# Four-layer transformer forward pass: attention, MLP, RWKV/convolution hybrids, FFN and MoE

A Trainium2 kernel in Tile, and a series of changes to it. Each change is traced through the code, then its result is given.

The kernel runs 256 tokens of width 1024 through two attention and MLP layers, then two hybrid layers, the first followed by a feed-forward block and the second by a mixture-of-experts block. `unit` loads each weight block by a DMA into `wraw` and splits it into a high and a low F32R part; `mm3` multiplies with three matmuls into PSUM, ScalarE evaluates the activations, and VectorE does the elementwise work. In `hybrid_layer` the gates and the convolution branches share the tag "tg" with 14 slots, and each gate is kept until `merge` multiplies it into a branch output. A tile takes a slot of its tag at its first write and returns it after its last access; all semaphores are derived from the recorded reads and writes of the tiles.

## The inputs

The reference program's inputs, by name, type and shape:

~~~text
x: float32 [1, 256, 1024]
attn_norm: float32 [2, 1024]
w_in: float32 [2, 1024, 5376]
qn_a: float32 [2, 64]
kn_a: float32 [2, 64]
qn_b: float32 [2, 64]
kn_b: float32 [2, 64]
sinks: float32 [2, 8]
qn_c: float32 [2, 32]
kn_c: float32 [2, 32]
lam_q1: float32 [2, 32]
lam_k1: float32 [2, 32]
lam_q2: float32 [2, 32]
lam_k2: float32 [2, 32]
subln: float32 [2, 64]
w_pa: float32 [2, 256, 1024]
w_pb: float32 [2, 512, 1024]
w_pc: float32 [2, 256, 1024]
w_out: float32 [2, 1024, 1024]
mlp_norm: float32 [2, 1024]
w_up: float32 [2, 1024, 5632]
conv_w: float32 [2, 3, 5632]
conv_b: float32 [2, 5632]
w_down: float32 [2, 2816, 1024]
w_in_2: float32 [2, 1024, 6144]
rwkv_mu_2: float32 [2, 1792]
rwkv_w0_2: float32 [2, 512]
rwkv_w2_2: float32 [2, 64, 512]
rwkv_a0_2: float32 [2, 512]
rwkv_a2_2: float32 [2, 64, 512]
rwkv_g2_2: float32 [2, 128, 512]
rwkv_k_k_2: float32 [2, 512]
rwkv_k_a_2: float32 [2, 512]
rwkv_r_k_2: float32 [2, 8, 64]
rwkv_ln_g_2: float32 [2, 512]
rwkv_ln_b_2: float32 [2, 512]
rwkv_w_o_2: float32 [2, 512, 1024]
conf_dw_2: float32 [2, 31, 256]
conf_dw_b_2: float32 [2, 256]
conf_ln_g_2: float32 [2, 256]
conf_ln_b_2: float32 [2, 256]
conf_w_o_2: float32 [2, 256, 1024]
short_dw_2: float32 [2, 3, 256]
short_w_o_2: float32 [2, 256, 1024]
w_out_2: float32 [2, 1024, 1024]
ln1_g_2: float32 [2, 1024]
ln1_b_2: float32 [2, 1024]
ffn_w_gate_2: float32 [1, 1024, 2816]
ffn_w_up_2: float32 [1, 1024, 2816]
ffn_w_down_2: float32 [1, 2816, 1024]
moe_router_2: float32 [1, 1024, 8]
moe_w_gate_2: float32 [1, 8, 1024, 2816]
moe_w_up_2: float32 [1, 8, 1024, 2816]
moe_w_down_2: float32 [1, 8, 2816, 1024]
ln2_g_2: float32 [2, 1024]
ln2_b_2: float32 [2, 1024]
~~~

## The kernel

This version passes the check below. Parts that the changes do not touch are left out, as marked.

~~~python
import math
from contextlib import ExitStack
import numpy as np
import concourse.bass as bass
import concourse.tile as tile
from concourse import mybir
from concourse._compat import with_exitstack
F32 = mybir.dt.float32
F32R = mybir.dt.float32r
I32 = mybir.dt.int32
AF = mybir.ActivationFunctionType
ALU = mybir.AluOpType
AX = mybir.AxisListType
PSUM = bass.MemoryType.PSUM
T = 256
D = 1024
FF = 2816
NEG = -1.0e30
RAW_BUFS = 3
TG_BUFS = 4
R2_BUFS = 39
S2_BUFS = 15
B4_BUFS = 7
M2_BUFS = 13
HL_BUFS = 3
ALPHA = (2.0 * 2) ** 0.25
DECAY_C = math.exp(-0.5)
BC1 = {}
_o = 0
for _n, _s in (("qn_a", 64), ("kn_a", 64), ("qn_b", 64), ("kn_b", 64), ("qn_c", 32), ("kn_c", 32),
# ... lines 31 to 38 left out
for _n, _s in (("mu", 14), ("w0", 4), ("a0", 4), ("k_k", 4), ("k_a", 4), ("r_k", 4), ("ln_g", 4), ("ln_b", 4),
               ("dw", 62), ("dw_b", 2), ("cln_g", 2), ("cln_b", 2), ("sdw", 6)):
    COL2[_n] = (_o, _o + _s)
    _o += _s
COL2_N = _o
CST = {}
# ... lines 45 to 50 left out
CST_N = _o
def constants():
    c = np.zeros((128, CST_N), np.float32)
    def put(n, a):
        lo, hi = CST[n]
        c[:, lo:hi] = a
# ... lines 57 to 71 left out
    for b in (1, 2, 4, 8, 16, 32):
        rb, cb = s // b, t // b
        lev.append((rb % 2 == 1) & (cb == rb - 1))
    put("lev", np.concatenate(lev, 1))
    rb, cb = s, t
# ... lines 77 to 88 left out
    for dim in (64, 32):
# ... lines 90 to 92 left out
        cs, sn = np.cos(ang), np.sin(ang)
        rope.append(np.stack([np.concatenate([cs, cs], 1), np.concatenate([-sn, sn], 1)], 1))
    r = np.concatenate(rope, 2).reshape(2, 128, 2 * 96).transpose(1, 0, 2)
    return c, masks, bs.reshape(4, 256), np.ascontiguousarray(r, dtype=np.float32)
def units(w, kt, cols):
    k, n = w.shape[-2:]
    lead = w.shape[:-2]
    a = w.reshape(lead + (k // (128 * kt), kt, 128, n // cols, cols))
    nl = len(lead)
    a = a.transpose(tuple(range(nl)) + (nl + 3, nl, nl + 2, nl + 1, nl + 4))
    return np.ascontiguousarray(a).reshape(lead + (-1, 128, kt * cols))
def colvec(v):
    return np.ascontiguousarray(v.reshape(-1, 128).T)
QB_PERM = [0, 4, 1, 5, 2, 6, 3, 7]
def prep(inp):
# ... lines 108 to 122 left out
    wd = units(a["w_down"], 2, 1024)
    o["w1"] = np.concatenate(u + [g.reshape(2, 12, 128, 2048), wp, wo, wu, wd], 1)
    bc = [a[n][:, QB_PERM] if n == "sinks" else a[n] for n in BC1]
    o["bc1"] = np.concatenate(bc, 1)
# ... lines 127 to 134 left out
    g = units(wi[:, :, 3072:], 8, 256).reshape(2, 3, 4, 128, 2048).transpose(0, 2, 1, 3, 4)
    wp = units(np.concatenate([a["conf_w_o_2"], a["short_w_o_2"], a["rwkv_w_o_2"]], 1), 8, 256)
    wo = units(a["w_out_2"], 2, 1024)
    o["w2"] = np.concatenate([f, g.reshape(2, 12, 128, 2048), wp, wo], 1)
    gu = np.stack([a["ffn_w_gate_2"][0].reshape(D, 22, 128), a["ffn_w_up_2"][0].reshape(D, 22, 128)], 2)
    o["wf"] = np.concatenate([units(gu.reshape(D, 2 * FF), 8, 256), units(a["ffn_w_down_2"][0], 2, 1024)], 0)
    mg, mu_ = a["moe_w_gate_2"][0], a["moe_w_up_2"][0]
    blk = []
    for w in (mg, mu_):
        m = units(w[:, :, :2560], 4, 512).reshape(8, 5, 2, 128, 2048)
        t = units(w[:, :, 2560:], 8, 256)
        blk.append((m, t))
    main = np.stack([blk[0][0], blk[1][0]], 2).reshape(8, 20, 128, 2048)
    tail = np.concatenate([blk[0][1], blk[1][1]], 1)
# ... lines 149 to 155 left out
    for i in range(2):
        c = [colvec(a["rwkv_mu_2"][i])]
        for n in ("w0", "a0", "k_k", "k_a", "r_k", "ln_g", "ln_b"):
            c.append(colvec(a[f"rwkv_{n}_2"][i].reshape(-1)))
        c.append(a["conf_dw_2"][i].reshape(31, 2, 128).transpose(2, 1, 0).reshape(128, 62))
        for n in ("dw_b", "ln_g", "ln_b"):
            c.append(colvec(a[f"conf_{n}_2"][i]))
        c.append(a["short_dw_2"][i].reshape(3, 2, 128).transpose(2, 1, 0).reshape(128, 6))
        cols.append(np.concatenate(c, 1))
    o["col2"] = np.stack(cols)
    o["bc2"] = np.stack([a["ln1_g_2"], a["ln1_b_2"], a["ln2_g_2"], a["ln2_b_2"]], 1)
# ... lines 167 to 169 left out
class Kern:
    def __init__(self, ctx, tc, aps):
        self.tc, self.nc, self.a = tc, tc.nc, aps
        nc = self.nc
        E = ctx.enter_context
        self.cp = E(tc.tile_pool(name="cp", bufs=1))
        self.dp = E(tc.tile_pool(name="dp", bufs=1, space=bass.MemoryType.DRAM))
        self.nwp = 0
        self.mp = E(tc.tile_pool(name="mp", bufs=1))
        self.ps = E(tc.tile_pool(name="ps", bufs=1, space=PSUM))
        self.cst = self.cp.tile([128, CST_N], F32, name="cst")
        nc.gpsimd.dma_start(self.cst, aps["cst"])
        self.eps = {}
    def weights(self, ctx, raw, hl):
        self.wp = ctx.enter_context(self.tc.tile_pool(name="wp%d" % self.nwp, bufs=1))
        self.nwp += 1
        self.raw_bufs, self.hl_bufs = raw, hl
    def c(self, n):
        lo, hi = CST[n]
        return self.cst[:, lo:hi]
    def acc(self, shape, nm="acc"):
        return self.ps.tile(shape, F32, name="acc", bufs=4)
    def mmt(self, shape):
        return self.ps.tile(shape, F32, name="mm", bufs=2)
    def trt(self, shape):
        return self.ps.tile(shape, F32, name="tr", bufs=2)
    def unit(self, src, halves=(0, 1)):
        nc = self.nc
        raw = self.wp.tile([128, 2048], F32, name="wraw", bufs=self.raw_bufs)
        sl = slice(1024 * halves[0], 1024 * halves[-1] + 1024)
        nc.sync.dma_start(raw[:, sl], src[:, sl])
        hl = {}
        for n in halves:
            s = slice(1024 * n, 1024 * n + 1024)
            h = self.wp.tile([128, 1024], F32R, name="wh", bufs=self.hl_bufs)
            l = self.wp.tile([128, 1024], F32R, name="wl", bufs=self.hl_bufs)
            nc.scalar.activation(h, raw[:, s], AF.Copy)
            nc.vector.tensor_tensor(l, raw[:, s], h.bitcast(F32), op=ALU.subtract)
            hl[n] = (h, l)
        def get(c0, n):
            h, l = hl[c0 // 1024]
            c0 %= 1024
            return h[:, c0:c0 + n], l[:, c0:c0 + n]
        return get
    def mm3(self, out, st, mv, start, stop):
        nc = self.nc
        nc.tensor.matmul(out, st[0], mv[0], start=start, stop=False)
        nc.tensor.matmul(out, st[0], mv[1], start=False, stop=False)
        nc.tensor.matmul(out, st[1], mv[0], start=False, stop=stop)
    def split(self, h, l, src, scale=None):
        nc = self.nc
        if scale is None:
            nc.scalar.activation(h, src, AF.Copy)
            nc.vector.tensor_tensor(l, src, h.bitcast(F32), op=ALU.subtract)
        elif isinstance(scale, float):
            nc.scalar.activation(h, src, AF.Copy, scale=scale)
            nc.vector.scalar_tensor_tensor(l, src, scale, h.bitcast(F32), op0=ALU.mult, op1=ALU.subtract)
        else:
            nc.scalar.activation(h, src, AF.Identity, scale=scale)
            nc.vector.scalar_tensor_tensor(l, src, scale, h.bitcast(F32), op0=ALU.mult, op1=ALU.subtract)
    def rsq(self, ss, n, eps, name):
        nc = self.nc
        shp = list(ss.shape)
        big = shp[-1] > 16
        name, nb = ("big", 1) if big else (name, 2)
        v = self.mp.tile(shp, F32, name=name + "_v", bufs=nb)
        s = self.mp.tile(shp, F32, name=name + "_s", bufs=nb)
        r = self.mp.tile(shp, F32, name=name + "_r", bufs=nb)
        nc.vector.tensor_scalar(v, ss, 1.0 / n, eps, op0=ALU.mult, op1=ALU.add)
        nc.scalar.activation(s, v, AF.Sqrt)
        nc.vector.reciprocal(r, s)
        nc.vector.tensor_tensor(s, r, r, op=ALU.mult)
        nc.vector.tensor_tensor(s, s, v, op=ALU.mult)
        nc.vector.tensor_scalar(s, s, -0.5, 1.5, op0=ALU.mult, op1=ALU.add)
        nc.vector.tensor_tensor(r, r, s, op=ALU.mult)
        return r
    def transpose_x(self, src, gain=None):
        nc = self.nc
        h = self.mp.tile([128, 8, T], F32R, name="xTh", bufs=1)
        l = self.mp.tile([128, 8, T], F32R, name="xTl", bufs=1)
        for k2 in range(4):
            p = self.trt([128, 2, 2, 128])
            for k in range(2):
                for a in range(2):
                    nc.tensor.transpose(p[:, k, a, :], src[a, k2 // 2][:, (2 * (k2 % 2) + k) * 128:(2 * (k2 % 2) + k + 1) * 128],
                                        self.c("ident"))
            if gain is None:
                self.split(h[:, 2 * k2:2 * k2 + 2, :], l[:, 2 * k2:2 * k2 + 2, :], p.rearrange("p k a t -> p k (a t)"))
            else:
                for k in range(2):
                    kk = 2 * k2 + k
                    self.split(h[:, kk, :], l[:, kk, :], p[:, k].rearrange("p a t -> p (a t)"), gain[:, kk:kk + 1])
        return h, l
    def rms_T(self, x, gain):
        nc = self.nc
        s4 = self.mp.tile([128, 4], F32, name="ss4", bufs=2)
# ... lines 266 to 269 left out
        ss = self.mp.tile([128, 2], F32, name="ss", bufs=2)
# ... lines 271 to 278 left out
    def s2(self):
        return self.mp.tile([128, 512], F32, name="s2", bufs=S2_BUFS)
    def s2v(self):
        return self.s2().rearrange("p (a b) -> p a b", a=2)
    def load_x(self):
        self.x = {}
        for a in range(2):
            for h in range(2):
                self.x[a, h] = self.s2()
                self.nc.sync.dma_start(self.x[a, h], self.a["x"][a * 128:a * 128 + 128, h * 512:h * 512 + 512])
    def ws(self, out, u, xT, kts, col, cols=256, k0=0):
        for n, k in enumerate(kts):
            self.mm3(out, u(k * cols + col, 128), (xT[0][:, k0 + n], xT[1][:, k0 + n]),
                     n == 0, n == len(kts) - 1)
    def tgt(self):
        return self.gp.tile([128, 2, T], F32, name="tg", bufs=self.tg_bufs)
    def gate(self, src):
        u = self.unit(src)
        tg = self.tgt()
        p = self.mmt([128, 2, T])
        for m in range(2):
            self.ws(p[:, m], u, self.xT, range(8), m * 128)
        self.nc.scalar.activation(tg, p, AF.Tanh, scale=0.5)
        return tg
    def merge(self, m, u, yT, k0, kn, tg, acc=True):
        nc = self.nc
        p = self.trt([128, 2, T])
        for f in range(2):
            self.ws(p[:, f], u, yT, range(k0, k0 + kn), f * 128)
        nc.vector.scalar_tensor_tensor(tg, tg, 1.0, p, op0=ALU.add, op1=ALU.mult)
        if m is None:
            return tg
        nc.vector.tensor_tensor(m, m, tg, op=ALU.add)
        return m
    def w_out(self, srcs, ms):
        accs = [self.acc([128, 512]) for _ in range(4)]
        for j, s in enumerate(srcs):
            m = ms(j)
            mh, ml = self.hl_pair()
            self.split(mh, ml, m, 0.5)
            self.xs_unit(accs, self.unit(s), (mh, ml), j == 0, j == len(srcs) - 1)
        return accs
    def xs_unit(self, accs, u, xT, first, last):
        for k in range(2):
            for a in range(2):
                for hf in range(2):
                    ts = slice(a * 128, a * 128 + 128)
                    self.mm3(accs[2 * a + hf], (xT[0][:, k, ts], xT[1][:, k, ts]), u(k * 1024 + hf * 512, 512),
                             first and k == 0, last and k == 1)
    def norm_rope(self, ps, a, nh, d, ct, st, dst):
# ... lines 329 to 332 left out
        ss = self.ap_.tile([128, 16], F32, name="hss", bufs=2)
# ... lines 334 to 340 left out
        hh = nh // g
        t2 = sq
        v4 = lambda z, lo, hi: z[:, :n].rearrange("p (g h d) -> p g h d", g=g, d=d)[:, :, :, lo:hi]
        bc = lambda z, lo, hi: z[:, :, None, lo:hi].to_broadcast([128, g, hh, hi - lo])
        nc.vector.tensor_tensor(v4(dst, 0, d), v4(xn, 0, d), bc(ct, 0, d), op=ALU.mult)
        nc.vector.tensor_tensor(v4(t2, 0, d // 2), v4(xn, d // 2, d), bc(st, 0, d // 2), op=ALU.mult)
        nc.vector.tensor_tensor(v4(t2, d // 2, d), v4(xn, 0, d // 2), bc(st, d // 2, d), op=ALU.mult)
        nc.vector.tensor_tensor(dst[:, :n], dst[:, :n], t2[:, :n], op=ALU.add)
    def rope_tabs(self, bc):
        nc = self.nc
        rp = self.ap_.tile([128, 2, 2 * 96], F32, name="rope", bufs=1)
        nc.gpsimd.dma_start(rp, self.a["rope"])
        tabs = {}
        for nm, d, gl in (("a", 64, ("qn_a", "kn_a")), ("b", 64, ("qn_b",)), ("bk", 64, ("kn_b",)),
                          ("c", 32, ("qn_c", "kn_c"))):
            ct = self.ap_.tile([128, 2, len(gl), d], F32, name="ct" + nm, bufs=1)
            st = self.ap_.tile([128, 2, len(gl), d], F32, name="st" + nm, bufs=1)
            tab = rp.rearrange("p a (s e) -> p a s e", s=2)
            o = 0 if d == 64 else 64
            for gi, g in enumerate(gl):
# ... lines 361 to 369 left out
    def heads4(self, heads, masks, scale, sink=None):
        nc = self.nc
        mx = self.ap_.tile([128, 4, 2], F32, name="mx", bufs=2)
        nb = self.ap_.tile([128, 4, 2], F32, name="nb", bufs=2)
        den = self.ap_.tile([128, 4, 2], F32, name="den", bufs=2)
        r = self.ap_.tile([128, 4, 2], F32, name="rden", bufs=2)
        P = self.ap_.tile([128, 4, 384], F32, name="P", bufs=2)
        for h, (q, k) in enumerate(heads):
# ... lines 378 to 380 left out
            for t, sl in enumerate((slice(0, 128), slice(128, 384))):
                nc.vector.tensor_tensor_reduce(P[:, h, sl], s[:, sl], masks[:, sl], 1.0, NEG, op0=ALU.add, op1=ALU.max,
                                               accum_out=mx[:, h, t:t + 1])
        if sink is None:
            nc.vector.tensor_scalar(nb, mx, -scale, None, op0=ALU.mult)
        else:
            sk = sink[:, :, None].to_broadcast([128, 4, 2])
            nc.vector.scalar_tensor_tensor(nb, mx, scale, sk, op0=ALU.mult, op1=ALU.max)
            nc.vector.tensor_scalar(nb, nb, -1.0, None, op0=ALU.mult)
        for h in range(4):
            for t, sl in enumerate((slice(0, 128), slice(128, 384))):
                nc.scalar.activation(P[:, h, sl], P[:, h, sl], AF.Exp, scale=scale, bias=nb[:, h, t:t + 1],
                                     accum_out=den[:, h, t:t + 1])
        if sink is not None:
            es = self.ap_.tile([128, 4, 2], F32, name="es", bufs=2)
# ... lines 396 to 400 left out
    def pT(self, p, eng):
        nc = self.nc
        t = self.trt([128, 3, 128])
        for b in range(3):
            nc.tensor.transpose(t[:, b, :], p[:, b * 128:(b + 1) * 128], self.c("ident"))
        o = self.ap_.tile([128, 3, 128], F32, name="pT", bufs=3)
        if eng:
            nc.scalar.activation(o, t, AF.Copy)
        else:
            nc.vector.tensor_copy(o, t)
        return o
    def attn_layer(self, i):
        nc, a_ = self.nc, self.a
        w = a_["w1"]
        ctx = ExitStack()
        with ctx:
            self.weights(ctx, 3, 4)
            self.ap_ = ctx.enter_context(self.tc.tile_pool(name="ap%d" % i, bufs=1))
            self.gp, self.tg_bufs = self.ap_, 12
            col = self.ap_.tile([128, COL1_N], F32, name="col1", bufs=1)
            nc.gpsimd.dma_start(col, a_["col1"][i])
            bc = self.ap_.tile([128, BC1_N], F32, name="bc1", bufs=1)
            nc.gpsimd.dma_start(bc, a_["bc1"][i:i + 1].to_broadcast([128, BC1_N]))
            B = lambda n: bc[:, BC1[n][0]:BC1[n][1]]
            tabs = self.rope_tabs(bc)
            masks = self.ap_.tile([128, 2, 384], F32, name="masks", bufs=1)
            nc.gpsimd.dma_start(masks, a_["masks"])
            lp = self.ap_.tile([128, 2, 32], F32, name="lp", bufs=1)
            l2 = self.ap_.tile([128, 2], F32, name="l2", bufs=1)
            nlam = self.ap_.tile([128, 1], F32, name="nlam", bufs=1)
# ... lines 431 to 437 left out
            sg = self.ap_.tile([128, 64], F32, name="sg", bufs=1)
# ... lines 439 to 441 left out
            V = self.ap_.tile([128, 2, 640], F32, name="V", bufs=1)
            QA = self.ap_.tile([128, 5, T], F32, name="Q", bufs=2)
            QB = self.ap_.tile([128, 5, T], F32, name="Q", bufs=2)
            QC = self.ap_.tile([128, 5, T], F32, name="Q", bufs=2)
            def to_T(src, nb, dst, b0, a):
                p = self.trt([128, nb, 128])
                for b in range(nb):
                    nc.tensor.transpose(p[:, b], src[:, b * 128:(b + 1) * 128], self.c("ident"))
                nc.scalar.activation(dst[:, b0:b0 + nb, a * 128:(a + 1) * 128], p, AF.Copy)
            for g in range(4):
                us = [self.unit(w[i, 2 * g + kh]) for kh in range(2)]
# ... lines 453 to 478 left out
            yh = self.ap_.tile([128, 8, T], F32R, name="yTh", bufs=1)
            yl = self.ap_.tile([128, 8, T], F32R, name="yTl", bufs=1)
            self.yT = (yh, yl)
            def hd(Q, qb, kb, base, n):
                return Q[base:base + n, qb, :], Q[base:base + n, kb, :]
            def plain(heads, mk, scale, sink, vcols, kt0):
                P, r = self.heads4(heads, masks[:, mk], scale, sink)
                for t, sl in enumerate((slice(0, 128), slice(128, 384))):
                    nc.vector.tensor_tensor(P[:, :, sl], P[:, :, sl],
# ... lines 488 to 505 left out
            for hp in range(2):
                P, r = self.heads4([hd(QC, hp, 2 + hp, 32 * c, 32) for c in range(4)], masks[:, 0],
                                   32 ** -0.5, None)
                rl = self.ap_.tile([128, 4, 2], F32, name="rl", bufs=2)
# ... lines 510 to 525 left out
            ss = self.ap_.tile([128, 8], F32, name="ycs", bufs=1)
# ... lines 527 to 536 left out
            self.split(yh[:, 6:8], yl[:, 6:8], p.rearrange("p b a t -> p b (a t)"))
            tg = [[self.gate(w[i, 9 + 3 * j + b]) for b in range(3)] for j in range(4)]
            def merged(j):
                u = self.unit(w[i, 21 + j])
                m = None
                for b, (k0, kn) in enumerate(((0, 2), (2, 4), (6, 2))):
                    m = self.merge(m, u, tuple(z[:, k0:k0 + kn] for z in self.yT), k0, kn, tg[j][b])
                return m
            self.hl_pair = lambda: [self.ap_.tile([128, 2, T], F32R, name=n, bufs=1) for n in ("mh", "ml")]
            accs = self.w_out([w[i, 25 + j] for j in range(4)], merged)
            for a in range(2):
                for hf in range(2):
                    nc.vector.tensor_tensor(self.x[a, hf], self.x[a, hf], accs[2 * a + hf], op=ALU.add)
    def mlp_layer(self, i):
        nc, a_ = self.nc, self.a
        w = a_["w1"]
        ctx = ExitStack()
        self.weights(ctx, 4, 7)
        fp = ctx.enter_context(self.tc.tile_pool(name="fp%d" % i, bufs=1))
        col = fp.tile([128, COL1_N], F32, name="col1", bufs=1)
        nc.gpsimd.dma_start(col, a_["col1"][i])
        cw = col[:, COL1["conv_w"][0]:COL1["conv_w"][1]]
        cb = col[:, COL1["conv_b"][0]:COL1["conv_b"][1]]
        with ctx:
            xT = self.rms_T(self.x, col[:, COL1["mlp_norm"][0]:COL1["mlp_norm"][1]])
            accs = [self.acc([128, 512]) for _ in range(4)]
            for j in range(22):
# ... lines 564 to 568 left out
                for m in range(2):
                    f = 2 * j + m
                    nc.scalar.activation(y[:, m], p[:, m], AF.Identity, scale=cw[:, 88 + f:89 + f], bias=cb[:, f:f + 1])
                    for s in (1, 2):
                        nc.vector.scalar_tensor_tensor(y[:, m, s:], p[:, m, :T - s],
                                                       cw[:, (2 - s) * 44 + f:(2 - s) * 44 + f + 1], y[:, m, s:],
                                                       op0=ALU.mult, op1=ALU.add)
                if j % 2 == 0:
                    gt = (fp.tile([128, 2, T], F32R, name="gh", bufs=2), fp.tile([128, 2, T], F32R, name="gl", bufs=2))
# ... lines 578 to 584 left out
    def glu(self, fp, g, v, gh, gl):
        nc = self.nc
        n = g.shape[-1]
        th = fp.tile([128, n], F32, name="th", bufs=2)
        nc.scalar.activation(th, g, AF.Tanh, scale=0.5)
        nc.vector.scalar_tensor_tensor(th, th, 1.0, g, op0=ALU.add, op1=ALU.mult)
        nc.vector.scalar_tensor_tensor(th, th, 0.5, v, op0=ALU.mult, op1=ALU.mult)
        self.split(gh, gl, th)
    def fm_pair(self, u, xT):
        p = self.mmt([128, 2, T])
        for m in range(2):
            self.ws(p[:, m], u, xT, range(8), m * 128)
        return p
    def conv_fm(self, dst, src, taps, n, bias=None):
        nc = self.nc
        if bias is None:
            nc.scalar.activation(dst, src, AF.Identity, scale=taps[:, n - 1:n])
        else:
            nc.scalar.activation(dst, src, AF.Identity, scale=taps[:, n - 1:n], bias=bias)
        for s in range(1, n):
            nc.vector.scalar_tensor_tensor(dst[:, s:], src[:, :T - s], taps[:, n - 1 - s:n - s], dst[:, s:],
                                           op0=ALU.mult, op1=ALU.add)
    def hybrid_layer(self, i):
        nc, a_ = self.nc, self.a
        w = a_["w2"]
        ctx = ExitStack()
        with ctx:
            self.weights(ctx, 2, 3)
            rp = self.rp = ctx.enter_context(self.tc.tile_pool(name="rp%d" % i, bufs=1))
            self.gp, self.tg_bufs = rp, 14
            col = rp.tile([128, COL2_N], F32, name="col2", bufs=1)
            nc.gpsimd.dma_start(col, a_["col2"][i])
            C = lambda n: col[:, COL2[n][0]:COL2[n][1]]
            lora = rp.tile([128, 2, 512], F32, name="lora", bufs=1)
            nc.gpsimd.dma_start(lora, a_["lora"][i].rearrange("p (s n) -> p s n", s=2))
            bsel = rp.tile([4, 2, 128], F32, name="bsel", bufs=1)
            nc.gpsimd.dma_start(bsel, a_["bsel"].rearrange("p (f m) -> p f m", f=2))
            hc = rp.tile([128, 14 + 8 + 8 + 62 + 4], F32, name="hc", bufs=1)
            om, hw0, ha0 = hc[:, 0:14], hc[:, 14:18], hc[:, 18:22]
            hka, oka, dwh = hc[:, 22:26], hc[:, 26:30], hc[:, 30:92]
            hlg, hlb = hc[:, 92:94], hc[:, 94:96]
            V = nc.vector
# ... lines 627 to 630 left out
            V.tensor_scalar(oka, C("k_a"), -0.5, 1.0, op0=ALU.mult, op1=ALU.add)
            V.tensor_scalar(dwh, C("dw"), 0.5, None, op0=ALU.mult)
            V.tensor_scalar(hlg, C("cln_g"), 0.5, None, op0=ALU.mult)
            V.tensor_scalar(hlb, C("cln_b"), 0.5, None, op0=ALU.mult)
            rst = rp.tile([128, 512], F32, name="rst", bufs=1)
# ... lines 636 to 638 left out
            spill = self.dp.tile([128, 4, 512], F32, name="spill", bufs=1)
# ... lines 640 to 642 left out
            ytiles = lambda: (rp.tile([128, 4, T], F32R, name="yTh", bufs=1), rp.tile([128, 4, T], F32R, name="yTl", bufs=1))
            yT2 = yh, yl = ytiles()
            def shifted(p, f0, dst):
                for m in range(2):
                    f = f0 + m
                    nc.scalar.activation(dst[:, m], p[:, m], AF.Identity, scale=om[:, f:f + 1])
                    V.scalar_tensor_tensor(dst[:, m, 1:], p[:, m, :T - 1], C("mu")[:, f:f + 1], dst[:, m, 1:],
                                           op0=ALU.mult, op1=ALU.add)
            pq = self.s2v()
            shifted(self.fm_pair(self.unit(w[i, 0]), xT), 12, pq)
            nc.scalar.activation(pq[0:64, 0], pq[0:64, 0], AF.Tanh)
            nc.scalar.activation(pq[:, 1], pq[:, 1], AF.Tanh, scale=0.5)
            V.tensor_scalar(pq[:, 1], pq[:, 1], 1.0, 0.5, op0=ALU.add, op1=ALU.mult)
            finals = []
            for g in range(2):
                tl = []
                for n, f0 in ((1, 4), (2, 0), (3, 8)):
                    t = rp.tile([128, 2, T], F32, name="krv"[n - 1] + "t", bufs=1)
                    shifted(self.fm_pair(self.unit(w[i, 3 * g + n]), xT), f0 + 2 * g, t)
                    tl.append(t)
                finals.append(self.rwkv_group(g, ytiles, tl[1], tl[0], tl[2], pq, lora, bsel, rst, C, hw0, ha0, hka, oka))
            th = self.tgt()
            p = self.fm_pair(self.unit(w[i, 7]), xT)
            nc.scalar.activation(th, p, AF.Tanh, scale=0.5)
            p = self.fm_pair(self.unit(w[i, 8]), xT)
            u = self.tgt()
            V.scalar_tensor_tensor(u, th, 1.0, p, op0=ALU.add, op1=ALU.mult)
            cv = self.tgt()
            for m in range(2):
                self.conv_fm(cv[:, m], u[:, m], dwh[:, 31 * m:31 * m + 31], 31, C("dw_b")[:, m:m + 1])
            gc = self.tgt()
            nc.scalar.activation(gc, self.fm_pair(self.unit(w[i, 9]), xT), AF.Copy)
            p = self.fm_pair(self.unit(w[i, 10]), xT)
            q = self.tgt()
            V.tensor_tensor(q, gc, p, op=ALU.mult)
            sy = self.tgt()
            for m in range(2):
                self.conv_fm(sy[:, m], q[:, m], C("sdw")[:, 3 * m:3 * m + 3], 3)
            p = self.fm_pair(self.unit(w[i, 11]), xT)
            V.tensor_tensor(sy, sy, p, op=ALU.mult)
            self.split(yh[:, 2:4], yl[:, 2:4], sy)
            mu = self.trt([128, T])
            for m in range(2):
                nc.tensor.matmul(mu, self.c("ones"), cv[:, m], start=m == 0, stop=m == 1)
            d = self.tgt()
            for m in range(2):
                V.scalar_tensor_tensor(d[:, m], mu, -1.0 / 256, cv[:, m], op0=ALU.mult, op1=ALU.add)
            sq = self.tgt()
            nc.scalar.activation(sq, d, AF.Square)
            vr = self.trt([128, T])
            for m in range(2):
                nc.tensor.matmul(vr, self.c("ones"), sq[:, m], start=m == 0, stop=m == 1)
            r = self.rsq(vr, 256, 1e-5, "cf")
            V.tensor_tensor(d, d, r[:, None, :].to_broadcast([128, 2, T]), op=ALU.mult)
            th = self.tgt()
            z = self.tgt()
            for m in range(2):
                nc.scalar.activation(th[:, m], d[:, m], AF.Tanh, scale=hlg[:, m:m + 1], bias=hlb[:, m:m + 1])
                nc.scalar.activation(z[:, m], d[:, m], AF.Identity, scale=C("cln_g")[:, m:m + 1],
                                     bias=C("cln_b")[:, m:m + 1])
            V.scalar_tensor_tensor(z, th, 1.0, z, op0=ALU.add, op1=ALU.mult)
            self.split(yh[:, 0:2], yl[:, 0:2], z, 0.5)
            ms, tg0 = [], []
            for j in range(4):
                tg0.append(self.gate(w[i, 12 + 3 * j]))
                t1, t2 = [self.gate(w[i, 13 + 3 * j + b]) for b in range(2)]
                u = self.unit(w[i, 24 + j], (0,))
                m = self.merge(None, u, tuple(z[:, 0:2] for z in yT2), 0, 2, t1)
                ms.append(self.merge(m, u, tuple(z[:, 2:4] for z in yT2), 2, 2, t2))
            for fin in finals:
                fin()
            def merged(j):
                u = self.unit(w[i, 24 + j], (1,))
                return self.merge(ms[j], u, self.yT, 4, 4, tg0[j])
            self.hl_pair = lambda: [rp.tile([128, 2, T], F32R, name="m2", bufs=M2_BUFS) for n in range(2)]
            accs = self.w_out([w[i, 28 + j] for j in range(4)], merged)
            for n, k in enumerate(self.x):
                self.x[k] = self.s2()
                nc.gpsimd.dma_start(self.x[k], spill[:, n])
        self.post_ln(i, 0, accs)
    def rwkv_group(self, g, ytiles, r, k, v, pq, lora, bsel, rst, C, hw0, ha0, hka, oka):
        nc, V, rp = self.nc, self.nc.vector, self.rp
        HF = (slice(0, 64), slice(64, 128))
        fc = lambda z: z.rearrange("p f (c t) -> p (f c) t", t=64)
        big = lambda n: rp.tile([128, 8, 128], F32, name="b4", bufs=B4_BUFS)
        med = lambda n: rp.tile([128, 8, 64], F32, name="m2", bufs=M2_BUFS)
        def lo(sl, x):
            p = self.acc([128, 2, T])
            for m in range(2):
                f = 2 * g + m
                nc.tensor.matmul(p[:, m], lora[sl, x, f * 128:(f + 1) * 128], pq[sl, x], start=True, stop=True)
            return p
        F = range(2 * g, 2 * g + 2)
        p = lo(slice(0, 64), 0)
        tz = self.s2v()
        for m, f in enumerate(F):
            nc.scalar.activation(tz[:, m], p[:, m], AF.Tanh, scale=0.5, bias=hw0[:, f:f + 1])
        p = lo(slice(64, 128), 0)
        ta = self.s2v()
        for m, f in enumerate(F):
            nc.scalar.activation(ta[:, m], p[:, m], AF.Tanh, scale=0.5, bias=ha0[:, f:f + 1])
        V.tensor_scalar(tz, tz, 1.0, -0.5 * DECAY_C, op0=ALU.add, op1=ALU.mult)
        L = self.s2v()
# ... lines 746 to 748 left out
        nc.scalar.activation(Pi, L, AF.Exp)
        nc.scalar.activation(Pv, L, AF.Exp, scale=-1.0)
        PC = rp.tile([128, 8, 1], F32, name="PC", bufs=2)
        V.tensor_copy(PC, fc(Pi)[:, :, 63:64])
# ... lines 753 to 758 left out
        rn = rp.tile([4, T], F32, name="rn", bufs=1)
        t8 = rp.tile([4, T], F32, name="t8", bufs=1)
# ... lines 761 to 771 left out
        for m, f in enumerate(F):
            nc.scalar.activation(kp[:, m], ta[:, m], AF.Identity, scale=hka[:, f:f + 1], bias=oka[:, f:f + 1])
        V.tensor_tensor(kp, kp, k, op=ALU.mult)
        V.scalar_tensor_tensor(ta, ta, 1.0, kk, op0=ALU.add, op1=ALU.mult)
        BE, KR = big("BE"), big("KR")
# ... lines 777 to 789 left out
        MN = []
        for h, sl in enumerate(HF):
            mn = big("MN%d" % h)
            for q in range(2):
                p = self.acc([128, 4, 128])
                for c in range(4):
                    nc.tensor.matmul(p[:, c], BE[sl, 4 * q + c], KR[sl, 4 * q + c], start=True, stop=True)
                V.tensor_tensor(mn[:, 4 * q:4 * q + 4], p, mk[:, None, :].to_broadcast([128, 4, 128]), op=ALU.mult)
            MN.append(mn)
        ident = self.c("ident")
        BT = big("BT")
# ... lines 801 to 811 left out
        SV = [med("SV%d" % h) for h in range(2)]
# ... lines 813 to 822 left out
        def tiles(out, lhs, rhs):
            for c in range(8):
                for h, sl in enumerate(HF):
                    nc.tensor.matmul(out[sl, c], lhs(h, sl, c), rhs(h, sl, c), start=True, stop=True)
# ... lines 827 to 833 left out
        for l in range(1, 6):
            p = self.acc([128, 8, 64])
            tiles(p, lambda h, sl, c: MN[h][sl, c, 0:64], lambda h, sl, c: Ti[sl, c])
            X = med("X")
# ... lines 838 to 846 left out
        KT = med("KT")
# ... lines 848 to 850 left out
        W = med("W")
# ... lines 852 to 858 left out
        S = None
        cf = lambda z, c: z.rearrange("p (f c) t -> p f c t", f=2)[:, :, c]
        for c in range(4):
# ... lines 862 to 870 left out
            if c < 3:
# ... lines 872 to 875 left out
                Sn = rp.tile([128, 2, 64], F32, name="S", bufs=3)
# ... lines 877 to 890 left out
            if c < 3:
                S = Sn
# ... lines 893 to 900 left out
        for m, f in enumerate(F):
            nc.scalar.activation(ob[:, m], ob[:, m], AF.Identity, scale=C("ln_g")[:, f:f + 1], bias=C("ln_b")[:, f:f + 1])
        V.tensor_tensor(ob, ob, bv, op=ALU.add)
        V.tensor_tensor(ob, ob, lo(slice(0, 128), 1), op=ALU.mult)
        def final():
            if g == 0:
                self.yT = ytiles()
            self.split(self.yT[0][:, 2 * g:2 * g + 2], self.yT[1][:, 2 * g:2 * g + 2], ob)
        return final
    def head_sum(self, sq):
        s = self.trt([4, T])
        sel = self.c("sel4").rearrange("p (f h) -> p f h", f=2)
        for m in range(2):
            self.nc.tensor.matmul(s, sel[:, m], sq[:, m], start=m == 0, stop=m == 1)
        return s
    def head_bcast(self, bsel, r):
        p = self.acc([128, 2, T])
        for m in range(2):
            self.nc.tensor.matmul(p[:, m], bsel[:, m], r, start=True, stop=True)
        return p
    def post_ln(self, i, n, accs):
# ... lines 922 to 930 left out
        mv = mp.tile([128, 2, 2], F32, name="mv", bufs=2)
        for a in range(2):
            st = mp.tile([128, 2, 6], F32, name="bnst", bufs=2)
            for hf in range(2):
                if accs is not None:
                    V.scalar_tensor_tensor(x[a, hf], x[a, hf], ALPHA, accs[2 * a + hf], op0=ALU.mult, op1=ALU.add)
                V.bn_stats(st[:, hf], x[a, hf])
# ... lines 938 to 943 left out
                V.scalar_tensor_tensor(xv, xv, r[:, a:a + 1], gb[1, hf], op0=ALU.mult, op1=ALU.add)
    def ffn_layer(self, i):
        nc = self.nc
        w = self.a["wf"]
        ctx = ExitStack()
        with ctx:
            self.weights(ctx, 4, 7)
            fp = ctx.enter_context(self.tc.tile_pool(name="ff", bufs=1))
            xT = self.transpose_x(self.x)
            accs = [self.acc([128, 512]) for _ in range(4)]
            for j in range(22):
                p = self.fm_pair(self.unit(w[j]), xT)
                if j % 2 == 0:
                    gt = (fp.tile([128, 2, T], F32R, name="gh", bufs=2), fp.tile([128, 2, T], F32R, name="gl", bufs=2))
# ... lines 958 to 961 left out
    def moe_layer(self, i):
        nc, V, a_ = self.nc, self.nc.vector, self.a
        w = a_["wm"]
        x = self.x
        xp = x
        xT = self.transpose_x(xp)
        ctx = ExitStack()
        with ctx:
            self.weights(ctx, 4, 4)
            ep = self.ep = ctx.enter_context(self.tc.tile_pool(name="ep", bufs=1))
            t_ = lambda shape, n, dt=F32, b=1: ep.tile(shape, dt, name=n, bufs=b)
            rr = t_([128, 8, 8], "rr")
            nc.gpsimd.dma_start(rr, a_["router"].rearrange("p (k e) -> p k e", k=8))
            rh, rl = t_([128, 8, 8], "rh", F32R), t_([128, 8, 8], "rl", F32R)
            self.split(rh, rl, rr)
# ... lines 977 to 1023 left out
            xh = self.mp.tile([128, 2, D], F32R, name="xTh", bufs=1)
            xl = self.mp.tile([128, 2, D], F32R, name="xTl", bufs=1)
            for a in range(2):
                for h in range(2):
                    sl = slice(h * 512, h * 512 + 512)
                    self.split(xh[:, a, sl], xl[:, a, sl], xp[a, h])
                    nc.scalar.activation(xp[a, h], xp[a, h], AF.Copy, scale=ALPHA)
            regs = [nc.values_load(cnt[0:1, e:e + 1], min_val=0, max_val=T) for e in range(8)]
            for e in range(8):
# ... lines 1033 to 1037 left out
    def r2(self, *shape):
        t = self.ep.tile([128, 512], F32R, name="r2", bufs=R2_BUFS)
        if len(shape) == 2:
            return t.rearrange("p (a b) -> p a b", a=shape[0])
        return t
    def expert(self, e, w, xs, pos, We, xp, nb):
# ... lines 1044 to 1046 left out
        for b in range(nb):
            d = ep.tile([128, 2, 128], F32R, name="Dm", bufs=3)
            for a in range(2):
                V.tensor_scalar(d[:, a], self.c("iota"), pos[b][:, a, e:e + 1], None, op0=ALU.is_equal)
            Dm.append(d)
            p = self.trt([128, 2, 128])
            for a in range(2):
                nc.tensor.transpose(p[:, a], d[:, a].bitcast(F32), self.c("ident"))
            t = ep.tile([128, 2, 128], F32R, name="Et", bufs=3)
# ... lines 1056 to 1071 left out
        GT = []
# ... lines 1073 to 1122 left out
    def block2(self, layers, nof=False):
        for i in layers:
            self.hybrid_layer(i)
            if nof:
                return
            if i == 0:
                self.ffn_layer(i)
            else:
                self.moe_layer(i)
    def store_x(self, out):
        for (a, h), t in self.x.items():
            self.nc.sync.dma_start(out[a * 128:a * 128 + 128, h * 512:h * 512 + 512], t)
    def block1(self, layers):
        for i in layers:
            self.attn_layer(i)
            self.mlp_layer(i)
@with_exitstack
def tile_kernel(ctx, tc, aps, out, b1=(0, 1), b2=(0, 1), nof=False):
    k = Kern(ctx, tc, aps)
    k.load_x()
    k.block1(b1)
    k.block2(b2, nof)
    k.store_x(out)
def kernel(**inputs):
    import concourse.bacc as _bacc
    from concourse.bass_utils import run_bass_kernel_spmd as _run
    arrays = prep(inputs)
    nc = _bacc.Bacc("TRN2", target_bir_lowering=False, num_devices=1)
    aps = {n: nc.dram_tensor(f"in_{n}_dram", v.shape, mybir.dt.from_np(v.dtype), kind="ExternalInput").ap()
           for n, v in arrays.items()}
    out = nc.dram_tensor("out_0_dram", (T, D), F32, kind="ExternalOutput").ap()
    with tile.TileContext(nc) as tc:
        tile_kernel(tc, aps, out)
    r = _run(nc, [{f"in_{n}_dram": v for n, v in arrays.items()}], core_ids=[0])
    return r.results[0]["out_0_dram"].reshape(1, T, D)
~~~

## The check

Each version is built for the chip and then run in the instruction-level simulator with its race detector on. The run must end, and the outputs must be finite and agree with the reference within bounds. A version can fail by a data race (a PSUM bank conflict among them), a semaphore race, a deadlock, NaN or inf, wrong values, a read of memory that it has not written, or a refusal by the build. The simulator fills memory that was never written with NaN and refuses most reads of bytes that still belong to an earlier tile. Tile gives a tile its slot at its first write; tiles of one tag take their slots in the order in which the code first writes them, while other ready work may be reordered; a deadlock over slots is found when the kernel is built.

## Change 1, to the kernel above

~~~diff
--- before.py
+++ after.py
@@ -21,6 +21,7 @@
 R2_BUFS = 39
 S2_BUFS = 15
 B4_BUFS = 7
+NG1 = 4
 M2_BUFS = 13
 HL_BUFS = 3
 ALPHA = (2.0 * 2) ** 0.25
@@ -667,9 +668,6 @@
             p = self.fm_pair(self.unit(w[i, 8]), xT)
             u = self.tgt()
             V.scalar_tensor_tensor(u, th, 1.0, p, op0=ALU.add, op1=ALU.mult)
-            cv = self.tgt()
-            for m in range(2):
-                self.conv_fm(cv[:, m], u[:, m], dwh[:, 31 * m:31 * m + 31], 31, C("dw_b")[:, m:m + 1])
             gc = self.tgt()
             nc.scalar.activation(gc, self.fm_pair(self.unit(w[i, 9]), xT), AF.Copy)
             p = self.fm_pair(self.unit(w[i, 10]), xT)
@@ -681,6 +679,11 @@
             p = self.fm_pair(self.unit(w[i, 11]), xT)
             V.tensor_tensor(sy, sy, p, op=ALU.mult)
             self.split(yh[:, 2:4], yl[:, 2:4], sy)
+            tg = [[self.gate(w[i, 12 + 3 * j + b]) for b in range(3)] for j in range(NG1)]
+            cv = self.tgt()
+            for m in range(2):
+                self.conv_fm(cv[:, m], u[:, m], dwh[:, 31 * m:31 * m + 31], 31, C("dw_b")[:, m:m + 1])
+            tg += [[self.gate(w[i, 12 + 3 * j + b]) for b in range(3)] for j in range(NG1, 4)]
             mu = self.trt([128, T])
             for m in range(2):
                 nc.tensor.matmul(mu, self.c("ones"), cv[:, m], start=m == 0, stop=m == 1)
@@ -713,7 +716,7 @@
                 fin()
             def merged(j):
                 u = self.unit(w[i, 24 + j], (1,))
-                return self.merge(ms[j], u, self.yT, 4, 4, tg0[j])
+                return self.merge(ms[j], u, self.yT, 4, 4, tg[j][0])
             self.hl_pair = lambda: [rp.tile([128, 2, T], F32R, name="m2", bufs=M2_BUFS) for n in range(2)]
             accs = self.w_out([w[i, 28 + j] for j in range(4)], merged)
             for n, k in enumerate(self.x):
~~~

In `hybrid_layer` the `cv` convolution moves behind a new list `tg` of twelve gates, `merged` reads `tg[j][0]`, and the later loop still computes its own gates. Two things are to be checked: whether the 14 "tg" slots cover every tile live at once, with `u` held until `conv_fm` reads it, and whether `tg[j][0]` holds the values `tg0[j]` held.

`tgt()` draws from 14 slots. First writes now run `th`, `u`, `gc`, `q`, `sy`, twelve gates, `cv`, `d`, `sq`, `th`, `z`, then the loop's twelve gates; `range(NG1, 4)` with `NG1 = 4` adds none. Only `tg[j][0]` has a reader, so the other eight return their slots once Tanh has written them. Across the gates `u` and four gates are held; `cv` makes six, and the last tap of `conv_fm` ends `u`, a name no line rebinds before that. The four gates with `cv`, `d`, `sq`, `th` and `z` are nine. In the loop `tg0` is unread, `t1` lives on as `ms[j]` and `t2` ends in the add: four gates, four sums and two more are ten. Fourteen slots suffice.

With `b` at 0, `self.gate(w[i, 12 + 3 * j + b])` loads `w[i, 12 + 3 * j]`, the block `tg0[j]` loads. `gate` reads `self.xT`, which no line between the two places assigns. Nothing overwrites `tg[j][0]` before `merged` does, so the values are equal.

Verdict: it passes the check.

Result: the version passed the check.

## Change 2, on top of change 1

This one passes the check and is taken as given; a later change starts from it.

~~~diff
--- before.py
+++ after.py
@@ -668,6 +668,9 @@
             p = self.fm_pair(self.unit(w[i, 8]), xT)
             u = self.tgt()
             V.scalar_tensor_tensor(u, th, 1.0, p, op0=ALU.add, op1=ALU.mult)
+            cv = self.tgt()
+            for m in range(2):
+                self.conv_fm(cv[:, m], u[:, m], dwh[:, 31 * m:31 * m + 31], 31, C("dw_b")[:, m:m + 1])
             gc = self.tgt()
             nc.scalar.activation(gc, self.fm_pair(self.unit(w[i, 9]), xT), AF.Copy)
             p = self.fm_pair(self.unit(w[i, 10]), xT)
~~~

## Change 3, on top of change 2

~~~diff
--- before.py
+++ after.py
@@ -21,7 +21,7 @@
 R2_BUFS = 39
 S2_BUFS = 15
 B4_BUFS = 7
-NG1 = 4
+NG1 = 3
 M2_BUFS = 13
 HL_BUFS = 3
 ALPHA = (2.0 * 2) ** 0.25
@@ -708,13 +708,11 @@
                                      bias=C("cln_b")[:, m:m + 1])
             V.scalar_tensor_tensor(z, th, 1.0, z, op0=ALU.add, op1=ALU.mult)
             self.split(yh[:, 0:2], yl[:, 0:2], z, 0.5)
-            ms, tg0 = [], []
+            ms = []
             for j in range(4):
-                tg0.append(self.gate(w[i, 12 + 3 * j]))
-                t1, t2 = [self.gate(w[i, 13 + 3 * j + b]) for b in range(2)]
                 u = self.unit(w[i, 24 + j], (0,))
-                m = self.merge(None, u, tuple(z[:, 0:2] for z in yT2), 0, 2, t1)
-                ms.append(self.merge(m, u, tuple(z[:, 2:4] for z in yT2), 2, 2, t2))
+                m = self.merge(None, u, tuple(z[:, 0:2] for z in yT2), 0, 2, tg[j][1])
+                ms.append(self.merge(m, u, tuple(z[:, 2:4] for z in yT2), 2, 2, tg[j][2]))
             for fin in finals:
                 fin()
             def merged(j):
~~~

The change sets `NG1` to 3, removes the gates from the merge loop, and lets the merges read `tg[j][1]` and `tg[j][2]`. Two things are to be checked: whether the 14 "tg" slots hold all twelve gates together with `cv`, `d`, `sq`, `th` and `z` as each is first written, and whether each merge receives the gate of its own branch.

With the loop's own gates gone, all twelve tiles in `tg` have readers: `tg[j][1]` and `tg[j][2]` in the merge loop, `tg[j][0]` in `merged`. First writes run nine gates, `cv`, three gates, `d`, `sq`, `th`, `z`. Twelve gates and `cv` are 13, and `d` is the 14th. `cv` ends when `d` is complete and `sq` takes its slot; `sq` ends after the `vr` matmuls and `th` takes that one. Twelve gates, `d` and `th` now fill all 14, and the Identity `activation` into `z` needs a fifteenth.

`d` is held because `z` is computed from it, and `th` because `scalar_tensor_tensor(z, th, 1.0, z, ...)` reads it. No gate can end: the first merge reads `yh[:, 0:2]`, which `split` writes from `z`; the second adds to that merge's `m`; `merged` needs new `ytiles()`, whose single "yTh" slot waits for those merges to finish reading the old one. Every holder waits for `z`.

The branches themselves are right: `tg[j][1]` comes from `w[i, 13 + 3 * j]` and `tg[j][2]` from `w[i, 14 + 3 * j]`, the blocks of `t1` and `t2`. The slots alone deadlock the build.

Verdict: it deadlocks.

Result: the version deadlocked.

~~~text
DeadlockException: Deadlock detected!
Tile yTh_11666 (needed by I-11668, InstActivation from kernel.py::223) is waiting for a slot of tag 'yTh' (without tag= or offset=, a tile's tag is its name) of pool 'rp0' (bufs=1); all of that tag's slots are held by yTh_8691.
Tile wraw_11713 (needed by I-11714, InstDMACopy from kernel.py::201) is waiting for a slot of tag 'wraw' (without tag= or offset=, a tile's tag is its name) of pool 'wp4' (bufs=2); all of that tag's slots are held by wraw_11631, wraw_11676.
Tile wh_11633 (needed by I-11635, InstActivation from kernel.py::207) is waiting for a slot of tag 'wh' (without tag= or offset=, a tile's tag is its name) of pool 'wp4' (bufs=3); all of that tag's slots are held by wh_11528, wh_11563, wh_11598.
[cut]
~~~

## Change 4, on top of change 1

~~~diff
--- before.py
+++ after.py
@@ -21,7 +21,7 @@
 R2_BUFS = 39
 S2_BUFS = 15
 B4_BUFS = 7
-NG1 = 4
+NG1 = 2
 M2_BUFS = 13
 HL_BUFS = 3
 ALPHA = (2.0 * 2) ** 0.25
@@ -705,13 +705,11 @@
                                      bias=C("cln_b")[:, m:m + 1])
             V.scalar_tensor_tensor(z, th, 1.0, z, op0=ALU.add, op1=ALU.mult)
             self.split(yh[:, 0:2], yl[:, 0:2], z, 0.5)
-            ms, tg0 = [], []
+            ms = []
             for j in range(4):
-                tg0.append(self.gate(w[i, 12 + 3 * j]))
-                t1, t2 = [self.gate(w[i, 13 + 3 * j + b]) for b in range(2)]
                 u = self.unit(w[i, 24 + j], (0,))
-                m = self.merge(None, u, tuple(z[:, 0:2] for z in yT2), 0, 2, t1)
-                ms.append(self.merge(m, u, tuple(z[:, 2:4] for z in yT2), 2, 2, t2))
+                m = self.merge(None, u, tuple(z[:, 0:2] for z in yT2), 0, 2, tg[j][1])
+                ms.append(self.merge(m, u, tuple(z[:, 2:4] for z in yT2), 2, 2, tg[j][2]))
             for fin in finals:
                 fin()
             def merged(j):
~~~

The change sets `NG1` to 2, so six gates precede `cv` and six follow it, and the merges take their gates from `tg` instead of computing them. Two things are to be checked: whether `tg[j][1]` and `tg[j][2]` match the former `t1` and `t2`, and whether 14 "tg" slots suffice for twelve held gates plus the tiles from `cv` through `z`.

`t1` and `t2` came from `w[i, 13 + 3 * j + b]` with `b` 0 and 1. `tg[j][1]` and `tg[j][2]` come from `w[i, 12 + 3 * j + b]` with `b` 1 and 2, the same blocks, 13 + 3j and 14 + 3j, so each merge receives its own gate.

The gates now stay live until the merges. First writes run six gates, `cv`, six gates, `d`, `sq`, `th`, `z`. `u` ends with the last convolution tap, which leaves twelve gates and `cv`, 13 slots; `d` is the 14th. `sq` reuses the slot of `cv`, and `th` that of `sq` once the `vr` matmuls have read it. Twelve gates, `d` and `th` hold all 14 when the Identity `activation` first writes `z`.

`d` waits for that `activation`, which reads it, and `th` for the `scalar_tensor_tensor` that multiplies it with `z`. The gates wait for merges: the first reads `yh[:, 0:2]`, split from `z`; the second adds to its result; `merged` follows only after the one "yTh" slot has been released by both. Thus `z` waits for slots that only work behind `z` can free.

Verdict: it deadlocks.

Result: the version deadlocked.

~~~text
DeadlockException: Deadlock detected!
Tile yTh_11603 (needed by I-11605, InstActivation from kernel.py::223) is waiting for a slot of tag 'yTh' (without tag= or offset=, a tile's tag is its name) of pool 'rp0' (bufs=1); all of that tag's slots are held by yTh_8691.
Tile wraw_11650 (needed by I-11651, InstDMACopy from kernel.py::201) is waiting for a slot of tag 'wraw' (without tag= or offset=, a tile's tag is its name) of pool 'wp4' (bufs=2); all of that tag's slots are held by wraw_11568, wraw_11613.
Tile wh_11570 (needed by I-11572, InstActivation from kernel.py::207) is waiting for a slot of tag 'wh' (without tag= or offset=, a tile's tag is its name) of pool 'wp4' (bufs=3); all of that tag's slots are held by wh_11465, wh_11500, wh_11535.
[cut]
~~~

## Change 5, on top of change 1

~~~diff
--- before.py
+++ after.py
@@ -21,7 +21,7 @@
 R2_BUFS = 39
 S2_BUFS = 15
 B4_BUFS = 7
-NG1 = 4
+NG1 = 2
 M2_BUFS = 13
 HL_BUFS = 3
 ALPHA = (2.0 * 2) ** 0.25
@@ -687,7 +687,7 @@
             mu = self.trt([128, T])
             for m in range(2):
                 nc.tensor.matmul(mu, self.c("ones"), cv[:, m], start=m == 0, stop=m == 1)
-            d = self.tgt()
+            d = cv
             for m in range(2):
                 V.scalar_tensor_tensor(d[:, m], mu, -1.0 / 256, cv[:, m], op0=ALU.mult, op1=ALU.add)
             sq = self.tgt()
@@ -698,20 +698,18 @@
             r = self.rsq(vr, 256, 1e-5, "cf")
             V.tensor_tensor(d, d, r[:, None, :].to_broadcast([128, 2, T]), op=ALU.mult)
             th = self.tgt()
-            z = self.tgt()
+            z = d
             for m in range(2):
                 nc.scalar.activation(th[:, m], d[:, m], AF.Tanh, scale=hlg[:, m:m + 1], bias=hlb[:, m:m + 1])
                 nc.scalar.activation(z[:, m], d[:, m], AF.Identity, scale=C("cln_g")[:, m:m + 1],
                                      bias=C("cln_b")[:, m:m + 1])
             V.scalar_tensor_tensor(z, th, 1.0, z, op0=ALU.add, op1=ALU.mult)
             self.split(yh[:, 0:2], yl[:, 0:2], z, 0.5)
-            ms, tg0 = [], []
+            ms = []
             for j in range(4):
-                tg0.append(self.gate(w[i, 12 + 3 * j]))
-                t1, t2 = [self.gate(w[i, 13 + 3 * j + b]) for b in range(2)]
                 u = self.unit(w[i, 24 + j], (0,))
-                m = self.merge(None, u, tuple(z[:, 0:2] for z in yT2), 0, 2, t1)
-                ms.append(self.merge(m, u, tuple(z[:, 2:4] for z in yT2), 2, 2, t2))
+                m = self.merge(None, u, tuple(z[:, 0:2] for z in yT2), 0, 2, tg[j][1])
+                ms.append(self.merge(m, u, tuple(z[:, 2:4] for z in yT2), 2, 2, tg[j][2]))
             for fin in finals:
                 fin()
             def merged(j):
~~~

The change sets `NG1` to 2, makes `d` and `z` names for the `cv` tile, and has the merges read the stored gates in `tg`. Two things are to be checked: whether each in-place write to `cv` comes after every read of the value it replaces, and whether twelve held gates plus `cv`, `sq` and `th` fit the 14 "tg" slots at every first write.

`mu` sums two matmuls that read `cv[:, 0]` and `cv[:, 1]`. The write of `d[:, m]` reads `mu`, so it follows both; it takes `cv[:, m]` as its own operand, element for element. `sq` reads `d` before `tensor_tensor(d, d, r...)` replaces it, because `r` comes from `vr`, which sums `sq`. For each `m`, Tanh reads `d[:, m]` into `th[:, m]` ahead of the Identity write to `z[:, m]`, and the recorded write-after-read on the shared tile orders the two. Identity and the final `scalar_tensor_tensor` again replace exactly the elements they read. Every old value is used before it is lost.

All twelve gates have readers and are held. First writes run `th`, `u`, `gc`, `q`, `sy`, six gates, `cv`, six gates, `sq`, `th`. At the last gate `u`, `cv` and twelve gates make at most 14, and `u` ends with the final tap, which needs no further slot. `sq` follows the taps through `mu` and is the 14th beside twelve gates and `cv`. `th` needs `r`, hence the end of the `vr` matmuls, and takes the slot of `sq`. `z` needs none, so 14 are enough.

Verdict: it passes the check.

Result: the version passed the check.
